# A change to a kernel

A Trainium2 kernel in Tile for eight cores. Each change is traced through the code before it is run; then its result is given, and at the end why.

## The inputs

From the reference program:

~~~python
D_MODEL = 1024
BATCH = 1
SEQ = 256
DEPTH = 1
DEC_BATCH = 1
DEC_SEQ = 2048
PAST_LEN = 128
CONV_WIDTH = D_MODEL // 2
CONV_GROUPS = 8
CONV_TAPS = 3
N_HEADS = 8
QK_NOPE_DIM = 64
QK_ROPE_DIM = 32
V_HEAD_DIM = 64
ATTN_WIDTH = N_HEADS * V_HEAD_DIM
Q_LORA_RANK = 384
KV_LORA_RANK = 256
MIX_WIDTH = CONV_WIDTH + ATTN_WIDTH
ROPE_THETA = 10000.0
Q_BLOCK = 128
NORM_EPS = 1e-6
SPLIT_SIZES = (CONV_WIDTH, CONV_WIDTH, CONV_WIDTH, CONV_WIDTH,
               Q_LORA_RANK, KV_LORA_RANK, QK_ROPE_DIM, ATTN_WIDTH)
IN_WIDTH = 4 * CONV_WIDTH + Q_LORA_RANK + KV_LORA_RANK + QK_ROPE_DIM + ATTN_WIDTH
kernel_name = "hymba_shortconv_mla_sandwich_encoder"
_drawn_inputs = setup_float32
def setup_float32(seed: int = 0) -> dict:
    key = jax.random.key(0)
    ks = jax.random.split(key, 12)
    f32 = jnp.float32
    nrm = lambda k, shp, scale: (jax.random.normal(k, shp, f32) * scale)
    return {
        "x_prompt": nrm(ks[0], (BATCH, SEQ, D_MODEL), 1.0),
        "x_sample": nrm(ks[1], (DEC_BATCH, DEC_SEQ, D_MODEL), 1.0),
        "norm_pre": 1.0 + nrm(ks[2], (DEPTH, D_MODEL), 0.02),
        "w_in": nrm(ks[3], (DEPTH, D_MODEL, IN_WIDTH), D_MODEL ** -0.5),
        "conv_w": nrm(ks[4], (DEPTH, CONV_TAPS, CONV_WIDTH), CONV_TAPS ** -0.5),
        "q_norm": 1.0 + nrm(ks[5], (DEPTH, Q_LORA_RANK), 0.02),
        "w_uq": nrm(ks[6], (DEPTH, Q_LORA_RANK, N_HEADS * (QK_NOPE_DIM + QK_ROPE_DIM)), Q_LORA_RANK ** -0.5),
        "kv_norm": 1.0 + nrm(ks[7], (DEPTH, KV_LORA_RANK), 0.02),
        "w_ukv": nrm(ks[8], (DEPTH, KV_LORA_RANK, N_HEADS * (QK_NOPE_DIM + V_HEAD_DIM)), KV_LORA_RANK ** -0.5),
        "w_out": nrm(ks[9], (DEPTH, MIX_WIDTH, D_MODEL), MIX_WIDTH ** -0.5),
        "norm_post": 1.0 + nrm(ks[10], (DEPTH, D_MODEL), 0.02),
    }
def setup_float32(seed=0):
    import zlib
    import numpy as np
    out = dict(_drawn_inputs(seed))
    spreads = {}
    factors = {'q_norm': 8.0, 'kv_norm': 8.0, 'norm_post': 4.123}
    for name, (base, spread) in spreads.items():
        noise = np.random.default_rng([zlib.crc32(name.encode()), seed]).standard_normal(out[name].shape)
        drawn = base * np.exp(spread * noise) if base else spread * noise
        out[name] = __import__('jax').numpy.asarray(drawn.astype(out[name].dtype))
    for name, factor in factors.items():
        out[name] = (out[name] * factor).astype(out[name].dtype)
    return out
def setup_inputs():
    return {k: jnp.asarray(v).astype(jnp.bfloat16) for k, v in setup_float32(0).items()}
~~~

## The kernel

This version passes the check below. Lines that stand in the diff are not repeated here, as marked.

~~~python
import math
import numpy as np
import concourse.bass as bass
import concourse.tile as tile
from concourse.libnrt import PhysicalAddress, get_dma_mask_from_physical, logical_to_physical_core_id
from concourse import mybir
F32 = mybir.dt.float32
F16 = mybir.dt.float16
BF = mybir.dt.bfloat16
AF = mybir.ActivationFunctionType
ALU = mybir.AluOpType
AX = mybir.AxisListType
ENG = mybir.EngineType
D = 1024
NT = 292
NK = 290
PO = 258
H = 8
EPS = 1e-6
GROUPS = [list(range(8))]
def input_shard_spec():
    return {}
def _tables():
    inv = 1.0 / (10000.0 ** (np.arange(0, 32, 2, dtype=np.float32) / 32.0))
    tab = np.ones((8, 128, 2 * NT + 1), np.float32)
    for r in range(8):
        pos = np.zeros(NT, np.float32)
        pos[1:257] = r * 256 + np.arange(256)
        pos[259:291] = r * 32 + np.arange(32)
        ang = (pos[None, :] * inv[:, None].astype(np.float32)).astype(np.float32)
        c, s = np.cos(ang), np.sin(ang)
        for j in range(4):
            tab[r, 32 * j : 32 * j + 32, 0:NT] = np.concatenate([c, c])
            tab[r, 32 * j : 32 * j + 32, NT : 2 * NT] = np.concatenate([-s, s])
        if r == 0:
            tab[r, 35, 2 * NT] = 0.0
            tab[r, 1, 2 * NT] = 0.0
        if r == 7:
            tab[r, 0, 2 * NT] = 0.0
            tab[r, 34, 2 * NT] = 0.0
    return tab
# ... lines 42 to 48 stand in the diff
        tc.psum_pool(name="ps", bufs=1) as ps,
        tc.manual_schedule(engines={ENG.PE, ENG.Activation, ENG.DVE, ENG.Pool, ENG.SP}),
    ):
        _body(tc, nc, ins, outs, tab_d, fold_d, cst, wk, ps)
def _body(tc, nc, ins, outs, tab_d, fold_d, cst, wk, ps):
    xs, xp = ins["x_sample"], ins["x_prompt"]
    w_in, w_uq, w_ukv, w_out = ins["w_in"], ins["w_uq"], ins["w_ukv"], ins["w_out"]
    y_p, y_s = outs
    state = {}
    def S():
        return ps.tile([128, 2, 512], F32, name="pS", tag="S", bufs=2)
    def Tt(dt=F32, shape=None):
# ... lines 61 to 70 stand in the diff
    ident_b = cst.tile([128, 128], BF, name="ident_b")
    warm = cst.tile([128, 512], BF, name="warm", tag="cv")
    ones256 = cst.tile([128, 128], BF, name="ones256")
    ones128 = cst.tile([128, 128], BF, name="ones128")
    lnc = cst.tile([128, 1], F32, name="lnc")
    def wtile(n, name):
        return cst.tile([128, 8, n], BF, name=name, tag=name)
    wkv, wql = wtile(288, "wkv"), wtile(384, "wql")
    wza, wzc, wu, wc, wb = (wtile(512, nm) for nm in ("wza", "wzc", "wu", "wc", "wb"))
    wukv = cst.tile([128, 2, 1024], BF, name="wukv", tag="wukv")
    wuq = cst.tile([128, 3, 768], BF, name="wuq", tag="wuq")
    wo = cst.tile([128, 8, D], BF, name="wo")
# ... lines 83 to 89 stand in the diff
    nc.gpsimd.dma_start(rows[11:13, :], ins["kv_norm"][0].rearrange("(k p) -> k p", p=128))
    nc.gpsimd.dma_start(rows[13:25, :], ins["conv_w"][0].rearrange("t (k p) -> (t k) p", p=128))
    pid = nc.partition_id([ENG.SP])
    pid_a = nc.partition_id([ENG.Activation])
# ... lines 94 to 111 stand in the diff
        nc.sync.dma_start(gpo[32 * j : 32 * j + 32, :], ins["norm_post"][0][js].partition_broadcast(32))
    nc.gpsimd.memset(ident[:], 0.0)
    nc.gpsimd.affine_select(
        out=ident[:], in_=ident[:], compare_op=ALU.not_equal, fill=1.0, base=0, pattern=[[-1, 128]], channel_multiplier=1
    )
    nc.vector.tensor_copy(ident_b[:], ident[:])
# ... lines 118 to 124 stand in the diff
    sqkv = cst.tile([128, 2, NT], BF, name="sqkv")
    wkp = cst.tile([128, 8, 128], BF, name="wkp", tag="wkp")
    wk_c = cst.tile([128, 2, 512], BF, name="wk_c")
    wqn = cst.tile([128, 3, 512], BF, name="wqn", tag="wqn")
# ... lines 129 to 135 stand in the diff
    nc.gpsimd.tensor_copy(wkp[:, :, 32:48], wkv[:, :, 272:288])
    nc.gpsimd.tensor_copy(wkp[:, :, 48:64], wkv[:, :, 256:272])
    for k in range(2):
        nc.gpsimd.tensor_copy(
            wk_c[:, k, :].rearrange("p (h d) -> p h d", d=64),
            wukv[:, k, :].rearrange("p (h e) -> p h e", e=128)[:, :, 0:64],
        )
    for k in range(3):
        src = wuq[:, k, :].rearrange("p (h e) -> p h e", e=96)
        pe = wqp[:, k, 0, :].rearrange("p (h e) -> p h e", e=32)
        sw = wqp[:, k, 1, :].rearrange("p (h e) -> p h e", e=32)
        nc.gpsimd.tensor_copy(pe, src[:, :, 64:96])
        nc.gpsimd.tensor_copy(sw[:, :, 0:16], src[:, :, 80:96])
        nc.gpsimd.tensor_copy(sw[:, :, 16:32], src[:, :, 64:80])
    for k in range(3):
        src = wuq[:, k, :].rearrange("p (h e) -> p h e", e=96)
        nc.gpsimd.tensor_copy(wqn[:, k, :].rearrange("p (h d) -> p h d", d=64), src[:, :, 0:64])
    pw = M(1)
    def spin(n):
        for _ in range(n):
            nc.tensor.matmul(pw[:], warm[:, 0:128], warm[:], start=True, stop=True)
    hT = cst.tile([128, 8, NT], F16, name="hT", tag="hT")
    scal = cst.tile([128, 25], F32, name="scal")
    sq_junk = cst.tile([128, D], BF, name="sq_junk")
    sq_junk2 = cst.tile([128, D], BF, name="sq_junk2", tag="gz")
    ss3 = [cst.tile([128, 1], F32, name=f"ssx{i}") for i in range(3)]
    ln3 = [cst.tile([128, 1], F32, name=f"lnx{i}") for i in range(3)]
    rs3 = [cst.tile([128, 1], F32, name=f"rsx{i}") for i in range(3)]
    dg3 = [cst.tile([128, 128], F16, name=f"dg{i}", tag=f"y{i}0") for i in range(3)]
    sizes = (128, 128, 36)
    def x_rstd(i):
        n = sizes[i]
        nc.scalar.activation(ln3[i][:n, :], ss3[i][:n, :], AF.Ln, scale=1.0 / D, bias=EPS)
        nc.scalar.activation(rs3[i][:n, :], ln3[i][:n, :], AF.Exp, scale=-0.5)
    def x_sq(i):
        n = sizes[i]
# ... lines 172 to 180 stand in the diff
        for k in range(8):
            nc.tensor.matmul(
                pt[:, k, 0:n], x_sb[i][:n, k * 128 : (k + 1) * 128], dg3[i][:n, :n], start=True, stop=True
            )
        return pt
# ... lines 186 to 191 stand in the diff
    nc.vector.scalar_tensor_tensor(
        sq_junk2[:], x_sb[1][:], 1.0, x_sb[1][:], ALU.mult, ALU.mult, accum_out=ss3[1][:]
    )
# ... lines 195 to 217 stand in the diff
    def proj2(w, jj):
        p = S()
        for e in range(2):
            proj(p[:, e, 0:NT], w, 2 * jj + e)
        return p
    rk = cst.tile([128, NT], F32, name="rk")
    mq = cst.tile([128, NT], F32, name="mq")
    latq = cst.tile([128, 3, NT], F16, name="latq")
    sqq = cst.tile([128, 3, NT], BF, name="sqq")
# ... lines 227 to 251 stand in the diff
    def k_up(jj):
        pk = S()
        for j2 in range(2):
# ... lines 255 to 267 stand in the diff
            nc.tensor.matmul(
                p[:, :], latkv[:, k, o : o + 128],
                wukv[:, k, :].rearrange("p (h e) -> p h e", e=128)[:, :, 64:128],
                start=(k == 0), stop=(k == 1),
            )
    k_up(0)
    k_up(1)
    KTa = cst.tile([97, 8, H, NK], F16, name="KTa")
    Va = cst.tile([128, 8, 2, H, 65], BF, name="Va")
    Vpa = cst.tile([128, 2, H, 65], BF, name="Vpa")
    gather = tc.collective(replica_groups=GROUPS, shared_outs=[KTa[:], Va[:], Vpa[:]], sems=2)
    cc = gather.__enter__()
    n = cc.remote_dma_broadcast_einops(
        KTa[:].rearrange("p r h t -> p r (h t)"), KT[:].rearrange("p h t -> p (h t)"),
        remote_sem=cc.sems[0], repeat="R p f -> S p R f",
    )
    wload(nc.gpsimd, wu, 0, 512)
    pqs.append(M(0)[:, 0:NT])
    proj(pqs[2], wql, 2)
    nc.scalar.activation(sqq[:, 2, :], pqs[2], AF.Square)
    pza = S()
    proj(pza[:, 0, 0:NT], wza, 0)
    pssq = M(1)
    for k in range(3):
        nc.tensor.matmul(pssq[:, 0:NT], ones128[:], sqq[:, k, :], start=(k == 0), stop=(k == 2))
    nc.scalar.activation(mq[:], pssq[:, 0:NT], AF.Ln, bias=3 * EPS)
    nc.scalar.activation(mq[:], mq[:], AF.Exp, scale=-0.5, bias=lnc[:, 0:1])
    for k in range(3):
        nc.vector.scalar_tensor_tensor(
            latq[:, k, :], pqs[k], scal[:, 8 + k : 9 + k], mq[:], ALU.mult, ALU.mult
        )
    proj(pza[:, 1, 0:NT], wza, 1)
    gz = cst.tile([128, 4, NT], BF, name="gz", tag="gz")
    gc = cst.tile([128, 4, NT], BF, name="gc")
    nc.scalar.activation(gz[:, 0:2, :], pza[:, :, 0:NT], AF.Silu)
    QT = cst.tile([97, H, NK], F16, name="QT")
    rab = cst.tile([128, 2, 2, NT], F16, name="rab", tag="rab")
    ra, rb = rab[:, 0], rab[:, 1]
    mixT = cst.tile([128, 8, NK], BF, name="mixT")
    tap = cst.tile([128, 3, NK], F32, name="tap", tag="wqp")
    cu = cst.tile([128, 4, NT], BF, name="cu", tag="wkp")
    cv = cst.tile([128, 4, NK], BF, name="cv", tag="cv")
    u_sb = cst.tile([128, 4, NT], BF, name="u_sb")
    def q_pe(e, dst, t0):
        p = S()
        for j in range(2):
            for k in range(3):
                nc.tensor.matmul(
                    p[:, j, 0:NT], wqp[:, k, e, j * 128 : j * 128 + 128], latq[:, k, :], start=(k == 0), stop=(k == 2)
                )
        nc.vector.tensor_tensor(
# ... lines 319 to 335 stand in the diff
    def conv_u(j):
        p = Tt()
        proj(p[:, 0:NT], wu, j)
        nc.scalar.activation(u_sb[:, j, :], p[:, 0:NT], AF.Copy)
    def conv_c(j):
        p = S()
        proj(p[:, 0, 0:NT], wc, j)
        wt = [scal[:, 13 + 4 * t + j : 14 + 4 * t + j] for t in range(3)]
        nc.vector.tensor_tensor(cu[:, j, :], p[:, 0, 0:NT], u_sb[:, j, :], ALU.mult)
        for t in range(3):
            nc.gpsimd.tensor_scalar_mul(tap[:, t, :], cu[:, j, t : t + NK], wt[t])
        nc.gpsimd.tensor_add(tap[:, 0, :], tap[:, 0, :], tap[:, 1, :])
        nc.gpsimd.tensor_add(tap[:, 0, :], tap[:, 0, :], tap[:, 2, :])
        nc.gpsimd.tensor_mul(cv[:, j, :], tap[:, 0, :], gc[:, j, 1 : 1 + NK])
    def conv_b(j):
        p = S()
        proj(p[:, 0, 0:NT], wb, j)
        nc.vector.tensor_tensor(mixT[:, j, :], p[:, 0, 1 : 1 + NK], cv[:, j, :], ALU.mult)
    gate(wza, gz, 1)
    q_pe(0, ra, 0)
    q_pe(1, rb, NT)
    for h in range(H):
        sl = slice(32 * (h % 4), 32 * (h % 4) + 32)
        (nc.vector if h < 4 else nc.gpsimd).tensor_tensor(
            QT[64:96, h, :], ra[sl, h // 4, 1 : 1 + NK], rb[sl, h // 4, 1 : 1 + NK], ALU.add
        )
    pv0, pv1, pv2 = M(0), M(1), Tt()
    v_up(0, pv0)
    v_up(1, pv1)
    v_up(2, pv2)
    nc.scalar.activation(V[:, 0, :, 0:64], pv0[:, :].rearrange("p (h d) -> p h d", d=64), AF.Copy)
    nc.scalar.activation(V[:, 1, :, 0:64], pv1[:, :].rearrange("p (h d) -> p h d", d=64), AF.Copy)
    nc.vector.tensor_copy(Vp[:, :, 0:64], pv2[0:32, :].rearrange("p (h d) -> p h d", d=64))
    m = cc.remote_dma_broadcast_einops(
        Va[:].rearrange("p r b h d -> p r (b h d)"), V[:].rearrange("p b h d -> p (b h d)"),
        remote_sem=cc.sems[1], repeat="R p f -> S p R f",
    )
    m += cc.remote_dma_broadcast_einops(
        Vpa[:].rearrange("p a h d -> p a (h d)"), Vp[:].rearrange("p h d -> p (h d)"),
        remote_sem=cc.sems[1], repeat="R (a p) f -> S (R p) a f", sizes={"a": 2},
    )
    wload(nc.gpsimd, wc, 1024, 1536)
    wload(nc.gpsimd, wb, 512, 1024)
    nc.gpsimd.dma_start(wo[:], w_out[0].rearrange("(k p) c -> p k c", p=128))
    nc.gpsimd.dma_start(gpost[:], ins["norm_post"][0].partition_broadcast(128))
    cc.wait_inc(cc.sems[0], n, acquire=[KTa[:]])
    cc.wait_inc(cc.sems[1], m, acquire=[Va[:], Vpa[:]])
    gather.__exit__(None, None, None)
    q_nope(0)
    q_nope(1)
# ... lines 386 to 394 stand in the diff
    PTs = [PTa[:, 0], PTa[:, 1], PTb[:]]
# ... lines 396 to 412 stand in the diff
        if c == 1:
            nm = wk.tile([128, 1], F16, name="nm", bufs=4)
# ... lines 415 to 462 stand in the diff
        nc.gpsimd.tensor_copy(
            KTp[:, a, :, :].rearrange("p h (r t) -> p h r t", t=16),
            KTa[:, :, :, PO + a * 16 : PO + a * 16 + 16].rearrange("p r h t -> p h r t"),
        )
    pst = {}
    def p_s():
        p = S()[:, 0]
        for h in range(H):
            nc.tensor.matmul(
                p[(h % 4) * 32 : (h % 4) * 32 + 32, (h // 4) * 256 : (h // 4) * 256 + 256],
                QT[0:96, h, PO : PO + 32], KTa[0:96, :, h, PO : PO + 32],
                start=True, stop=True, tile_position=(0, (h % 4) * 32), skip_group_check=True,
            )
        nm = cst.tile([128, 2], F16, name="nmp")
        nc.vector.tensor_reduce(nm[:], p.rearrange("p (g k) -> p g k", g=2), AX.X, ALU.max, negate=True)
        pst["nm"] = nm
    def p_row():
        pm = Tt()
        for g in range(2):
            nc.tensor.matmul(
                pm[:, g * 128 : g * 128 + 128], pst["nm"][:, g : g + 1].to_broadcast([128, 128]), ident[:],
                start=True, stop=True,
            )
        nc.scalar.activation(
            QT[96:97, :, PO : PO + 32], pm[96:97, 0:256].rearrange("p (h q) -> p h q", q=32), AF.Copy
        )
    def p_st():
        p = Tt()
        for a in range(2):
            for h in range(H):
                i = a * 8 + h
                nc.tensor.matmul(
                    p[:, i * 32 : i * 32 + 32], KTp[0:97, a, h, :],
                    QT[0:97, h, PO : PO + 32], start=True, stop=True,
                )
        ptp = cst.tile([128, 16, 32], BF, name="ptp")
        nc.scalar.activation(ptp[:], p[:].rearrange("p (k q) -> p k q", q=32), AF.Exp)
        pst["pt"] = ptp
    def p_pv():
        p = S()
        for h in range(H):
            for a in range(2):
                nc.tensor.matmul(
                    p[0:32, h // 4, (h % 4) * 65 : (h % 4) * 65 + 65], pst["pt"][:, a * 8 + h, :],
                    Vpa[:, a, h, :], start=(a == 0), stop=(a == 1),
                )
        rc = cst.tile([32, 2, 4], F32, name="rcp")
        ov = p[0:32, :, 0:260].rearrange("p g (h d) -> p g h d", d=65)
        nc.vector.reciprocal(rc[:], ov[:, :, :, 64])
        for g in range(2):
            nc.vector.tensor_tensor(
                att_p[:, g * 256 : g * 256 + 256].rearrange("p (h d) -> p h d", d=64),
                ov[:, g, :, 0:64], rc[:, g, :].unsqueeze(2).to_broadcast([32, 4, 64]), ALU.mult,
            )
    def p_t():
        pm = ps.tile([128, 4, 32], BF, name="pA", tag="S", bufs=2)
        for c in range(4):
            nc.tensor.transpose(pm[:, c, :], att_p[:, c * 128 : (c + 1) * 128], ident_b[0:32, 0:32])
# ... lines 521 to 560 stand in the diff
            for j in range(4):
                nc.tensor.matmul(
                    p[32 * j : 32 * j + 32, :], mixT[:, k, PO : PO + 32], wo[:, k, 256 * j : 256 * j + 256],
                    start=(k == 0), stop=(k == 7), tile_position=(0, 32 * j), skip_group_check=True,
                )
        ss = wk.tile([128, 1], F32, name="sso0")
        nc.scalar.activation(sq_junk[:, 0:256], p, AF.Square, accum_out=ss[:])
# ... lines 568 to 574 stand in the diff
        nc.scalar.activation(rstd[:], lnv[:], AF.Exp, scale=-0.5)
        t = yt[2][:, 0:256]
        nc.vector.scalar_tensor_tensor(t, pst["po"], rstd[:, 0:1], gpo[:], ALU.mult, ALU.mult)
        nc.vector.tensor_tensor(Y2[:], t, xpo[:], ALU.add)
    n = len(units)
    extra = {}
    for i, f in enumerate(
        [(conv_u, 2), (conv_c, 0), (conv_u, 3), (conv_c, 1), (conv_b, 0), (conv_c, 2), (conv_b, 1), (conv_c, 3),
         (conv_b, 2), None, (conv_b, 3)]
    ):
        if f:
# ... lines 586 to 593 stand in the diff
        if i + 1 < n and i % 4 != 1:
            row(i + 1)
        if i >= 1:
# ... lines 597 to 606 stand in the diff
        if i + 2 < n:
# ... lines 608 to 622 stand in the diff
    conv_u(0)
    s_pass(1, 0)
    conv_u(1)
    s_pass(1, 1)
# ... lines 627 to 647 stand in the diff
                logical_to_physical_core_id(arm.logical - rank + r, arm.node_id_4, trn_type="TRN2") for r in range(8)
            ]
            masks = [get_dma_mask_from_physical(p, phys[0]) for p in phys]
            if rank == 0:
                inc = sum(bin(m).count("1") for m in masks[1:])
# ... lines 653 to 663 stand in the diff
                            js, ps_ = slice(256 * j, 256 * j + 256), slice(32 * j, 32 * j + 32)
                            store(y_p[0, 0:32, js], Y2[ps_, :])
                            store(y_p[0, 32:256, js].rearrange("(r t) c -> t r c", t=32), Ya2[ps_, :, :])
            else:
# ... lines 668 to 675 stand in the diff
                        dst, src, remote_sem=cc2.sems[sem], pid=pa.pnc, routing_id=pa.rid, dma_engine_mask=masks[rank]
                    )
~~~

## The check

Each version is built for the chip and then run in the instruction-level simulator with its race detector on. The run must end, and the outputs must be finite and agree with the reference within bounds. A version can fail by a data race, a semaphore race, a deadlock, NaN or inf, wrong values, a read of memory that it has not written, or a refusal by the build. The simulator fills memory that was never written with NaN and refuses most reads of bytes that still belong to an earlier tile. Tile gives a tile its slot at its first write; tiles of one tag take their slots in the order in which the code first writes them, while other ready work may be reordered; a deadlock over slots is found when the kernel is built.

## Change 1, to the kernel above

~~~diff
--- before.py
+++ after.py
@@ -42,7 +42,8 @@
 def kernel(tc: tile.TileContext, ins: dict, outs: list) -> None:
     nc = tc.nc
     tab_d = nc.inline_tensor(_tables(), name="rope_tab")
-    fold_d = nc.inline_tensor(np.tile(np.eye(32, dtype=np.float32), (4, 4)), name="fold32")
+    fold_np = np.stack([np.tile(np.eye(32), (4, 4)), np.tile(np.eye(64), (2, 2))], axis=1).astype(np.float32)
+    fold_d = nc.inline_tensor(fold_np, name="fold")
     with (
         tc.sbuf_pool(name="cst", bufs=1) as cst,
         tc.sbuf_pool(name="wk", bufs=2) as wk,
@@ -61,10 +62,11 @@
         return ps.tile(shape or [128, 512], dt, name="pT", tag="T", bufs=2)
     def M(j, dt=F32, shape=None):
         return ps.tile(shape or [128, 512], dt, name=f"pM{j}", tag=f"M{j}")
-    x_sb = [cst.tile([128, D], BF, name=f"x{i}") for i in range(3)]
+    x_sb = [cst.tile([128, D], BF, name=f"x{i}", tag=f"x{i}") for i in range(3)]
     xpo = cst.tile([128, 256], BF, name="xpo")
     gpo = cst.tile([128, 256], BF, name="gpo")
-    fold = cst.tile([128, 128], F32, name="fold")
+    fold = cst.tile([128, 2, 128], F32, name="fold")
+    gpq = cst.tile([128, 512], BF, name="gpq")
     rows = cst.tile([25, 128], BF, name="rows")
     tab = cst.tile([128, 2 * NT + 1], F32, name="tab")
     ident = cst.tile([128, 128], F16, name="ident")
@@ -83,7 +85,9 @@
     gpost = cst.tile([128, D], BF, name="gpost")
     def wload(eng, t, c0, c1):
         eng.dma_start(t[:], w_in[0, :, c0:c1].rearrange("(k p) c -> p k c", p=128))
+    KT = cst.tile([97, H, NK], F16, name="KT")
     nc.vector.memset(warm[:], 0.0)
+    nc.vector.memset(KT[96:97, :, :], 1.0)
     nc.scalar.preload_act_table_set("natural_log_exp_and_others")
     nc.gpsimd.dma_start(rows[0:8, :], ins["norm_pre"][0].rearrange("(k p) -> k p", p=128))
     nc.gpsimd.dma_start(rows[8:11, :], ins["q_norm"][0].rearrange("(k p) -> k p", p=128))
@@ -94,18 +98,18 @@
     nc.sync.dma_start(x_sb[0][:], xs[0, bass.ds(pid * 256, 128), :])
     nc.scalar.dma_start(x_sb[1][:], xs[0, bass.ds(pid_a * 256 + 128, 128), :])
     nc.sync.dma_start(x_sb[2][2:34, :], xp[0, bass.ds(pid * 32, 32), :])
-    wload(nc.scalar, wkv, 2432, 2720)
-    nc.sync.dma_start(x_sb[2][0:1, :], xs[0, bass.ds((pid * 256 + 256) % 2048, 1), :])
-    nc.sync.dma_start(x_sb[2][35:36, :], xs[0, bass.ds((pid * 256 + 2047) % 2048, 1), :])
+    nc.scalar.dma_start(x_sb[2][0:1, :], xs[0, bass.ds((pid_a * 256 + 256) % 2048, 1), :])
     nc.sync.dma_start(x_sb[2][1:2, :], xp[0, bass.ds((pid * 32 + 255) % 256, 1), :])
+    nc.scalar.dma_start(x_sb[2][35:36, :], xs[0, bass.ds((pid_a * 256 + 2047) % 2048, 1), :])
     nc.sync.dma_start(x_sb[2][34:35, :], xp[0, bass.ds((pid * 32 + 32) % 256, 1), :])
+    wload(nc.sync, wkv, 2432, 2720)
     nc.sync.dma_start(tab[:], tab_d[bass.ds(pid, 1), :, :].rearrange("o p t -> (o p) t"))
     nc.sync.dma_start(wukv[:], w_ukv[0].rearrange("(k p) c -> p k c", p=128))
     wload(nc.sync, wql, 2048, 2432)
     nc.sync.dma_start(wuq[:], w_uq[0].rearrange("(k p) c -> p k c", p=128))
     wload(nc.sync, wza, 2720, 3232)
     wload(nc.sync, wzc, 1536, 2048)
-    nc.sync.dma_start(fold[:], fold_d[:, :])
+    nc.sync.dma_start(fold[:], fold_d[:, :, :])
     for j in range(4):
         js = slice(256 * j, 256 * j + 256)
         nc.sync.dma_start(xpo[32 * j : 32 * j + 32, :], xp[0, bass.ds(pid * 32, 32), js])
@@ -118,7 +122,6 @@
     nc.vector.memset(ones256[:], 1.0 / 256)
     nc.vector.memset(ones128[:], 1.0 / 128)
     nc.vector.memset(lnc[:], 0.5 * math.log(3.0) - 0.5 * math.log(96.0))
-    KT = cst.tile([97, H, NK], F16, name="KT")
     V = cst.tile([128, 2, H, 65], BF, name="V")
     Vp = cst.tile([32, H, 65], BF, name="Vp")
     latkv = cst.tile([128, 2, 388], F16, name="latkv")
@@ -129,7 +132,6 @@
     wqp = cst.tile([128, 3, 2, 256], BF, name="wqp", tag="wqp")
     nc.vector.memset(latkv[:, :, NT:388], 0.0)
     nc.gpsimd.memset(wkp[:, :, 64:128], 0.0)
-    nc.gpsimd.memset(KT[96:97, :, :], 1.0)
     nc.gpsimd.memset(V[:, :, :, 64:65], 1.0)
     nc.gpsimd.memset(Vp[:, :, 64:65], 1.0)
     nc.gpsimd.tensor_copy(wkp[:, :, 0:32], wkv[:, :, 256:288])
@@ -172,9 +174,8 @@
         nc.scalar.activation(sq_junk[:n, :], x_sb[i][:n, :], AF.Square, accum_out=ss3[i][:n, :])
     def x_diag(i):
         n = sizes[i]
-        if i == 2:
-            nc.vector.tensor_mul(rs3[i][:n, :], rs3[i][:n, :], tab[:n, 2 * NT : 2 * NT + 1])
-        nc.vector.tensor_scalar_mul(dg3[i][:n, :n], ident[:n, :n], rs3[i][:n, 0:1])
+        src = identm if i == 2 else ident
+        nc.scalar.activation(dg3[i][:n, :n], src[:n, :n], AF.Copy, scale=rs3[i][:n, 0:1])
     def x_t(i):
         n = sizes[i]
         pt = S()[:].rearrange("p a (b t) -> p (a b) t", t=128)
@@ -186,6 +187,7 @@
     def g_mul(dst, src, k0, k1):
         gb = scal[:, k0:k1].unsqueeze(2)
         nc.vector.tensor_tensor(dst, src, gb.to_broadcast(list(dst.shape)), ALU.mult)
+    identm = cst.tile([128, 36], F16, name="identm")
     spin(10)
     pr = M(0, BF, [128, 32])
     nc.tensor.transpose(pr[:, 0:25], rows[:, :], ident_b[0:25, 0:25])
@@ -195,23 +197,28 @@
     nc.vector.tensor_copy(scal[:], pr[:, 0:25])
     x_sq(0)
     x_rstd(0)
+    x_diag(0)
     x_rstd(1)
-    x_diag(0)
+    x_diag(1)
+    x_sq(2)
+    x_rstd(2)
     pt = x_t(0)
     spin(2)
-    x_diag(1)
-    g_mul(hT[:, :, 1:129], pt, 0, 8)
+    g_mul(hT[:, 0:4, 1:129], pt[:, 0:4, :], 0, 4)
+    g_mul(hT[:, 4:8, 1:129], pt[:, 4:8, :], 4, 8)
     pt = x_t(1)
     spin(3)
-    x_sq(2)
-    x_rstd(2)
+    g_mul(hT[:, 0:4, 129:257], pt[:, 0:4, :], 0, 4)
+    g_mul(hT[:, 4:8, 129:257], pt[:, 4:8, :], 4, 8)
+    xq2 = cst.tile([128, 2, 512], BF, name="xq2", tag="x1")
+    xq = [xq2[:, 0], xq2[:, 1]]
+    for e in range(2):
+        es, eq = slice(512 * e, 512 * e + 512), slice(64 * e, 64 * e + 64)
+        for j in range(2):
+            nc.sync.dma_start(xq[j][eq, :], xs[0, bass.ds(pid * 256 + 128 + 64 * j, 64), es])
+        nc.sync.dma_start(gpq[eq, :], ins["norm_post"][0][es].partition_broadcast(64))
+    nc.vector.tensor_scalar_mul(identm[0:36, :], ident[0:36, 0:36], tab[0:36, 2 * NT : 2 * NT + 1])
     x_diag(2)
-    g_mul(hT[:, 0:4, 129:257], pt[:, 0:4, :], 0, 4)
-    for k in range(4, 8):
-        nc.scalar.activation(hT[:, k, 129:257], pt[:, k, :], AF.Copy, scale=scal[:, k : k + 1])
-    pt = x_t(2)
-    g_mul(hT[:, :, 257:292], pt[:, :, 0:35], 0, 8)
-    g_mul(hT[:, :, 0:1], pt[:, :, 35:36], 0, 8)
     def proj(out, w, c):
         for k in range(8):
             nc.tensor.matmul(out, w[:, k, c * 128 : (c + 1) * 128], hT[:, k, :], start=(k == 0), stop=(k == 7))
@@ -227,25 +234,35 @@
     kr = cst.tile([32, 2, NT], F32, name="kr")
     kpe = cst.tile([32, NT], F16, name="kpe")
     pkv = S()
-    for k in range(2):
-        proj(pkv[:, k, 0:NT], wkv, k)
-    nc.scalar.activation(sqkv[:], pkv[:, :, 0:NT], AF.Square)
+    def proj_kv(c, t0, t1):
+        for k in range(8):
+            nc.tensor.matmul(
+                pkv[:, c, t0:t1], wkv[:, k, c * 128 : (c + 1) * 128], hT[:, k, t0:t1], start=(k == 0), stop=(k == 7)
+            )
+    proj_kv(0, 1, 257)
+    pt = x_t(2)
+    g_mul(hT[:, :, 257:292], pt[:, :, 0:35], 0, 8)
+    g_mul(hT[:, :, 0:1], pt[:, :, 35:36], 0, 8)
+    proj_kv(1, 1, 257)
+    proj_kv(0, 257, NT)
+    proj_kv(1, 257, NT)
+    nc.scalar.activation(sqkv[:, :, 1:NT], pkv[:, :, 1:NT], AF.Square)
     pkp = M(0)
     proj(pkp[:, 0:NT], wkp, 0)
     nc.vector.tensor_tensor(kr[:, 0, :], pkp[0:32, 0:NT], tab[0:32, 0:NT], ALU.mult)
     nc.vector.tensor_tensor(kr[:, 1, :], pkp[32:64, 0:NT], tab[32:64, NT : 2 * NT], ALU.mult)
     pss = M(1)
     for k in range(2):
-        nc.tensor.matmul(pss[:, 0:NT], ones256[:], sqkv[:, k, :], start=(k == 0), stop=(k == 1))
-    nc.scalar.activation(rk[:], pss[:, 0:NT], AF.Ln, bias=EPS)
-    nc.scalar.activation(rk[:], rk[:], AF.Exp, scale=-0.5)
+        nc.tensor.matmul(pss[:, 1:NT], ones256[:], sqkv[:, k, 1:NT], start=(k == 0), stop=(k == 1))
+    nc.scalar.activation(rk[:, 1:NT], pss[:, 1:NT], AF.Ln, bias=EPS)
+    nc.scalar.activation(rk[:, 1:NT], rk[:, 1:NT], AF.Exp, scale=-0.5)
     pqs = [Tt()[:, 0:NT], Tt()[:, 0:NT]]
     for k in range(2):
         proj(pqs[k], wql, k)
         nc.scalar.activation(sqq[:, k, :], pqs[k], AF.Square)
     for k in range(2):
         nc.vector.scalar_tensor_tensor(
-            latkv[:, k, 0:NT], pkv[:, k, 0:NT], scal[:, 11 + k : 12 + k], rk[:], ALU.mult, ALU.mult
+            latkv[:, k, 1:NT], pkv[:, k, 1:NT], scal[:, 11 + k : 12 + k], rk[:, 1:NT], ALU.mult, ALU.mult
         )
     nc.vector.tensor_tensor(kpe[:], kr[:, 0, :], kr[:, 1, :], ALU.add)
     nc.vector.tensor_copy(KT[64:96, :, :], kpe[:, 1 : 1 + NK].unsqueeze(1).to_broadcast([32, H, NK]))
@@ -255,13 +272,16 @@
             j = 2 * jj + j2
             for k in range(2):
                 nc.tensor.matmul(
-                    pk[:, j2, 0:NT], wk_c[:, k, j * 128 : (j + 1) * 128], latkv[:, k, 0:NT],
+                    pk[:, j2, 1:NT], wk_c[:, k, j * 128 : (j + 1) * 128], latkv[:, k, 1:NT],
                     start=(k == 0), stop=(k == 1),
                 )
-        for e in range(2):
-            sl = slice(64 * e, 64 * e + 64)
-            nc.vector.tensor_copy(KT[0:64, 4 * jj + e, :], pk[sl, 0, 1 : 1 + NK])
-            nc.scalar.activation(KT[0:64, 4 * jj + 2 + e, :], pk[sl, 1, 1 : 1 + NK], AF.Copy)
+        for j2 in range(2):
+            for e in range(2):
+                dst, src = KT[0:64, 4 * jj + 2 * j2 + e, :], pk[64 * e : 64 * e + 64, j2, 1 : 1 + NK]
+                if jj:
+                    nc.scalar.activation(dst, src, AF.Copy)
+                else:
+                    nc.vector.tensor_copy(dst, src)
     def v_up(j, p):
         o = (1, 129, 259)[j]
         for k in range(2):
@@ -319,17 +339,24 @@
             dst, p[:, :, 0:NT], tab[:, t0 : t0 + NT].unsqueeze(1).to_broadcast([128, 2, NT]), ALU.mult
         )
     def q_nope(jj):
-        p = S()
+        if jj:
+            pp = [Tt()[:], Tt()[:]]
+        else:
+            p = S()
+            pp = [p[:, 0], p[:, 1]]
         for j2 in range(2):
             j = 2 * jj + j2
             for k in range(3):
                 nc.tensor.matmul(
-                    p[:, j2, 0:NT], wqn[:, k, j * 128 : j * 128 + 128], latq[:, k, :], start=(k == 0), stop=(k == 2)
-                )
-        for e in range(2):
-            sl = slice(64 * e, 64 * e + 64)
-            nc.vector.tensor_copy(QT[0:64, 4 * jj + e, :], p[sl, 0, 1 : 1 + NK])
-            nc.scalar.activation(QT[0:64, 4 * jj + 2 + e, :], p[sl, 1, 1 : 1 + NK], AF.Copy)
+                    pp[j2][:, 0:NT], wqn[:, k, j * 128 : j * 128 + 128], latq[:, k, :], start=(k == 0), stop=(k == 2)
+                )
+        for j2 in range(2):
+            for e in range(2):
+                dst, src = QT[0:64, 4 * jj + 2 * j2 + e, :], pp[j2][64 * e : 64 * e + 64, 1 : 1 + NK]
+                if jj:
+                    nc.scalar.activation(dst, src, AF.Copy)
+                else:
+                    nc.vector.tensor_copy(dst, src)
     def gate(w, dst, jj):
         p = proj2(w, jj)
         nc.scalar.activation(dst[:, 2 * jj : 2 * jj + 2, :], p[:, :, 0:NT], AF.Silu)
@@ -386,9 +413,12 @@
     gate(wzc, gc, 0)
     gate(wzc, gc, 1)
     nc.scalar.preload_act_table_set("natural_log_exp_and_others")
-    units = [(b, h) for b in range(2) for h in range(H)]
+    units = [[(h, 0, 128, 0)] for h in range(H)]
+    for sub in range(2):
+        for h in (0, 1, 4, 5):
+            units.append([(h + 2 * e, 128 + 64 * sub, 64, 64 * e) for e in range(2)])
     att_all = cst.tile([128, 3, 512], BF, name="att_all", tag="wukv")
-    att = [att_all[:, 0], att_all[:, 1]]
+    att = [att_all[:, 0, 0:256], att_all[:, 0, 256:512], att_all[:, 1, 0:256], att_all[:, 1, 256:512]]
     att_p = att_all[0:32, 2]
     PTa = cst.tile([128, 2, 16, 128], BF, name="PTa", tag="wza")
     PTb = cst.tile([128, 16, 128], BF, name="PTb", tag="wql")
@@ -396,17 +426,17 @@
     PT = {}
     om = [M(j) for j in range(2)]
     def s_pass(i, c):
-        b, h = units[i]
         if c == 0:
             state[i] = wk.tile([128, 2], F32, name="nm2", bufs=4)
         nm2 = state[i]
         p = S()
         for e in range(2):
             r = 4 * c + 2 * e
-            nc.tensor.matmul(
-                p[:, e, :], QT[0:96, h, b * 128 : b * 128 + 128], KTa[0:96, r : r + 2, h, 0:256],
-                start=True, stop=True,
-            )
+            for h, q, nq, o in units[i]:
+                nc.tensor.matmul(
+                    p[o : o + nq, e, :], QT[0:96, h, q : q + nq], KTa[0:96, r : r + 2, h, 0:256],
+                    start=True, stop=True, tile_position=(0, o), skip_group_check=True,
+                )
         nc.vector.tensor_reduce(
             nm2[:, c : c + 1], p[:].rearrange("p a b -> p (a b)"), AX.X, ALU.max, negate=True
         )
@@ -415,48 +445,56 @@
             nc.vector.tensor_tensor(nm[:], nm2[:, 0:1], nm2[:, 1:2], ALU.min)
             state[i] = nm
     def row(i):
-        b, h = units[i]
+        h, q, nq, _ = units[i][0]
+        nh = len(units[i])
         pm = om[1 - (max(i - 2, 0) // 4) % 2][:, 384:512]
         nc.tensor.matmul(pm, state[i][:, 0:1].to_broadcast([128, 128]), ident[:], start=True, stop=True)
-        nc.scalar.activation(QT[96:97, h, b * 128 : b * 128 + 128], pm[96:97, :], AF.Copy)
+        nc.scalar.activation(
+            QT[96:97, h : h + 2 * nh - 1 : 2, q : q + nq], pm[96:97, :].rearrange("p (h q) -> p h q", q=nq), AF.Copy
+        )
     def st_pass(i, c):
-        b, h = units[i]
         pt = PTs[i % 3]
         PT[i] = pt
         p = Tt()
         for e in range(4):
             kt = 4 * c + e
             r, hf = kt // 2, kt % 2
-            nc.tensor.matmul(
-                p[:, e * 128 : e * 128 + 128], KTa[0:97, r, h, hf * 128 : hf * 128 + 128],
-                QT[0:97, h, b * 128 : b * 128 + 128], start=True, stop=True,
-            )
+            for h, q, nq, o in units[i]:
+                nc.tensor.matmul(
+                    p[:, e * 128 + o : e * 128 + o + nq], KTa[0:97, r, h, hf * 128 : hf * 128 + 128],
+                    QT[0:97, h, q : q + nq], start=True, stop=True,
+                )
         nc.scalar.activation(
             pt[:, 4 * c : 4 * c + 4, :], p[:].rearrange("p (k q) -> p k q", q=128), AF.Exp
         )
     def pv(i, half):
-        b, h = units[i]
-        hh = h % 4
-        o, pt = om[(i // 4) % 2][:, 0:260].rearrange("p (h d) -> p h d", d=65), PT[i]
+        g, hh = i // 4, i % 4
+        ob, pt = om[g % 2][:, 0:260].rearrange("p (h d) -> p h d", d=65), PT[i]
         for kt in range(8 * half, 8 * half + 8):
-            nc.tensor.matmul(
-                o[:, hh, :], pt[:, kt, :], Va[:, kt // 2, kt % 2, h, :], start=(kt == 0), stop=(kt == 15)
-            )
+            for h, q, nq, o in units[i]:
+                nc.tensor.matmul(
+                    ob[o : o + nq, hh, :], pt[:, kt, o : o + nq], Va[:, kt // 2, kt % 2, h, :],
+                    start=(kt == 0), stop=(kt == 15), tile_position=(0, o), skip_group_check=True,
+                )
         if hh == 3 and half == 1:
             rc = wk.tile([128, 4], F32, name="rc")
-            nc.vector.reciprocal(rc[:], o[:, :, 64])
+            nc.vector.reciprocal(rc[:], ob[:, :, 64])
             nc.vector.tensor_tensor(
-                att[b][:, (h - 3) * 64 : (h + 1) * 64].rearrange("p (h d) -> p h d", d=64),
-                o[:, :, 0:64], rc[:].unsqueeze(2).to_broadcast([128, 4, 64]), ALU.mult,
+                att[g].rearrange("p (h d) -> p h d", d=64),
+                ob[:, :, 0:64], rc[:].unsqueeze(2).to_broadcast([128, 4, 64]), ALU.mult,
             )
-    def att_t(b, g):
-        pm = ps.tile([128, 2, 128], BF, name="pA", tag="T" if (b, g) == (1, 1) else "S", bufs=2)
+    def att_t(g):
+        pm = ps.tile([128, 2, 128], BF, name="pA", tag="T" if g == 3 else "S", bufs=2)
         for e in range(2):
-            c = 2 * g + e
-            nc.tensor.transpose(pm[:, e, :], att[b][:, c * 128 : (c + 1) * 128], ident_b[:])
+            nc.tensor.transpose(pm[:, e, :], att[g][:, e * 128 : (e + 1) * 128], ident_b[:])
+        if g < 2:
+            ms, qs, gs, src = slice(4 + 2 * g, 6 + 2 * g), slice(0, 128), slice(1, 129), pm[:]
+        else:
+            ms, q = slice(4, 8), 128 + 64 * (g - 2)
+            qs, gs = slice(q, q + 64), slice(q + 1, q + 65)
+            src = pm[:].rearrange("p e (x q) -> p (e x) q", q=64)
         nc.vector.tensor_tensor(
-            mixT[:, 4 + 2 * g : 6 + 2 * g, b * 128 : b * 128 + 128], pm[:],
-            gz[:, 2 * g : 2 * g + 2, 1 + b * 128 : 129 + b * 128], ALU.mult,
+            mixT[:, ms, qs], src, gz[:, ms.start - 4 : ms.stop - 4, gs], ALU.mult
         )
     KTp = cst.tile([97, 2, H, 128], F16, name="KTp", tag="wuq")
     for a in range(2):
@@ -521,40 +559,62 @@
         nc.vector.tensor_tensor(
             mixT[:, 4:8, PO : PO + 32], pm[:], gz[:, :, PO + 1 : PO + 33], ALU.mult
         )
-    Y = [[cst.tile([128, 512], BF, name=f"Y{i}{e}", tag=f"y{i}{e}") for e in range(2)] for i in range(2)]
+    Y0 = [cst.tile([128, 512], BF, name=f"Y0{e}", tag=f"y{e}0") for e in range(2)]
+    Yq = [cst.tile([128, 512], BF, name=f"Yq{e}", tag=f"yq{e}") for e in range(2)]
     Y2 = cst.tile([128, 256], BF, name="Y2", tag="y20")
-    Ya = [
-        [cst.tile([128, 8, 512], BF, name=f"Ya{i}{e}", tag=(("wu", "wc"), ("wb", "wzc"))[i][e]) for e in range(2)]
-        for i in range(2)
-    ]
+    Ya0 = [cst.tile([128, 8, 512], BF, name=f"Ya0{e}", tag=("wu", "wc")[e]) for e in range(2)]
+    Yaq = [cst.tile([128, 8, 512], BF, name=f"Yaq{e}", tag=("wb", "wzc")[e]) for e in range(2)]
     Ya2 = cst.tile([128, 7, 256], BF, name="Ya2", tag="wkv")
-    po = {}
     yt = [cst.tile([128, D], BF, name=f"yt{i}", tag=("wqn", "wqp", "rab")[i]) for i in range(3)]
-    def out_mm(i, e, ks):
-        if i not in po:
+    p0 = []
+    def out_mm(e):
+        if e == 0:
             p = S()
-            po[i] = [p[:, 0], p[:, 1]]
-        for k in ks:
+            p0.extend([p[:, 0], p[:, 1]])
+        for k in range(8):
             nc.tensor.matmul(
-                po[i][e], mixT[:, k, i * 128 : i * 128 + 128], wo[:, k, e * 512 : e * 512 + 512],
-                start=(k == 0), stop=(k == 7),
+                p0[e], mixT[:, k, 0:128], wo[:, k, e * 512 : e * 512 + 512], start=(k == 0), stop=(k == 7)
             )
-    def out_norm(i, w):
-        p = po[i]
+    def out_norm():
         ss = [wk.tile([128, 1], F32, name=f"sso{e}") for e in range(2)]
         bias = wk.tile([128, 1], F32, name="bias")
         lnv = wk.tile([128, 1], F32, name="lnv")
         rstd = wk.tile([128, 1], F32, name="rstd")
         for e in range(2):
-            nc.scalar.activation(sq_junk[:, e * 512 : e * 512 + 512], p[e], AF.Square, accum_out=ss[e][:])
+            nc.scalar.activation(sq_junk[:, e * 512 : e * 512 + 512], p0[e], AF.Square, accum_out=ss[e][:])
         nc.vector.tensor_scalar(bias[:], ss[0][:], 1.0 / D, EPS, ALU.mult, ALU.add)
         nc.scalar.activation(lnv[:], ss[1][:], AF.Ln, scale=1.0 / D, bias=bias[:, 0:1])
         nc.scalar.activation(rstd[:], lnv[:], AF.Exp, scale=-0.5)
-        t = yt[i]
-        for c in range(0, D, w):
-            cs, e, es = slice(c, c + w), c // 512, slice(c % 512, c % 512 + w)
-            nc.vector.scalar_tensor_tensor(t[:, cs], p[e][:, es], rstd[:, 0:1], gpost[:, cs], ALU.mult, ALU.mult)
-            nc.vector.tensor_tensor(Y[i][e][:, es], t[:, cs], x_sb[i][:, cs], ALU.add)
+        for e in range(2):
+            t, es = yt[0][:, e * 512 : e * 512 + 512], slice(e * 512, e * 512 + 512)
+            nc.vector.scalar_tensor_tensor(t, p0[e], rstd[:, 0:1], gpost[:, es], ALU.mult, ALU.mult)
+            nc.vector.tensor_tensor(Y0[e][:], t, x_sb[0][:, es], ALU.add)
+    pq = {}
+    def q_mm(j, ks):
+        if j not in pq:
+            pq[j] = S()[:, 0]
+        for k in ks:
+            for e in range(2):
+                nc.tensor.matmul(
+                    pq[j][64 * e : 64 * e + 64, :], mixT[:, k, 128 + 64 * j : 192 + 64 * j],
+                    wo[:, k, e * 512 : e * 512 + 512],
+                    start=(k == 0), stop=(k == 7), tile_position=(0, 64 * e), skip_group_check=True,
+                )
+    def q_sq(j):
+        ss = wk.tile([128, 1], F32, name="ssq")
+        nc.scalar.activation(sq_junk[:, 512 * j : 512 * j + 512], pq[j], AF.Square, accum_out=ss[:])
+        pst["ssq"] = ss
+    def q_norm(j):
+        pf = Tt()
+        nc.tensor.matmul(pf[:, 0:1], fold[:, 1, :], pst["ssq"][:], start=True, stop=True)
+        lnv = wk.tile([128, 1], F32, name="lnv")
+        rstd = wk.tile([128, 1], F32, name="rstd")
+        nc.scalar.activation(lnv[:], pf[:, 0:1], AF.Ln, scale=1.0 / D, bias=EPS)
+        nc.scalar.activation(rstd[:], lnv[:], AF.Exp, scale=-0.5)
+        for c in range(0, 512, 256):
+            t, cs = yt[1][:, 512 * j + c : 512 * j + c + 256], slice(c, c + 256)
+            nc.vector.scalar_tensor_tensor(t, pq[j][:, cs], rstd[:, 0:1], gpq[:, cs], ALU.mult, ALU.mult)
+            nc.vector.tensor_tensor(Yq[j][:, cs], t, xq[j][:, cs], ALU.add)
     def p_out():
         p = S()[:, 0, 0:256]
         for k in range(8):
@@ -568,7 +628,7 @@
         pst["po"], pst["ss"] = p, ss
     def p_norm():
         pf = Tt()
-        nc.tensor.matmul(pf[:, 0:1], fold[:], pst["ss"][:], start=True, stop=True)
+        nc.tensor.matmul(pf[:, 0:1], fold[:, 0, :], pst["ss"][:], start=True, stop=True)
         lnv = wk.tile([128, 1], F32, name="lnv")
         rstd = wk.tile([128, 1], F32, name="rstd")
         nc.scalar.activation(lnv[:], pf[:, 0:1], AF.Ln, scale=1.0 / D, bias=EPS)
@@ -586,8 +646,6 @@
             extra[i] = f
     def unit(i):
         st_pass(i, 0)
-        if i == n - 1:
-            out_norm(0, 512)
         if i + 2 < n:
             s_pass(i + 2, 0)
         st_pass(i, 1)
@@ -597,10 +655,8 @@
             pv(i - 1, 0)
         if i in extra:
             extra[i][0](extra[i][1])
-        if i == n - 2:
-            out_mm(0, 1, range(8))
-        if i == n - 1:
-            out_mm(1, 0, range(4))
+        for f in late.get((i, 0), ()):
+            f()
         st_pass(i, 2)
         if i + 1 < n and i % 4 == 1:
             row(i + 1)
@@ -608,15 +664,19 @@
             s_pass(i + 2, 1)
         if i >= 1:
             pv(i - 1, 1)
+        for f in late.get((i, 1), ()):
+            f()
         st_pass(i, 3)
-        if i == n - 3:
-            out_mm(0, 0, range(8))
-        if i == n - 1:
-            out_mm(1, 1, range(4))
         if i in (5, 9, 13):
-            att_t(units[i - 2][0], units[i - 2][1] // 4)
+            att_t(i // 4 - 1)
         for f in prompt.get(i, ()):
             f()
+    late = {
+        (n - 2, 0): [lambda: out_mm(0)],
+        (n - 2, 1): [lambda: out_mm(1)],
+        (n - 1, 0): [out_norm, lambda: q_mm(0, range(4))],
+        (n - 1, 1): [lambda: q_mm(0, range(4, 8)), lambda: q_sq(0)],
+    }
     prompt = {4: [p_s], 5: [p_row], 6: [p_st], 7: [p_pv], 8: [p_t], 11: [p_out], 12: [p_norm]}
     s_pass(0, 0)
     s_pass(0, 1)
@@ -627,21 +687,23 @@
     row(0)
     for i in range(12):
         unit(i)
-    shared = [t[:] for y in Ya for t in y] + [Ya2[:]]
-    with tc.collective(replica_groups=GROUPS, shared_outs=shared, sems=7) as cc2:
+    shared = [t[:] for t in Ya0 + Yaq] + [Ya2[:]]
+    with tc.collective(replica_groups=GROUPS, shared_outs=shared, sems=6) as cc2:
         for i in range(12, n):
             unit(i)
         pv(n - 1, 0)
+        q_norm(0)
         pv(n - 1, 1)
-        for e in range(2):
-            out_mm(1, e, (4, 5))
-        att_t(1, 1)
-        for e in range(2):
-            out_mm(1, e, (6, 7))
-        out_norm(1, 256)
+        q_mm(1, (0, 1))
+        att_t(3)
+        q_mm(1, (2, 3))
+        q_mm(1, range(4, 8))
+        q_sq(1)
+        q_norm(1)
         ys = y_s[0].rearrange("(r b p) d -> b p r d", b=2, p=128)
+        yq = y_s[0].rearrange("(r g q) (e c) -> g e q r c", g=4, q=64, e=2)
         store = nc.sync.dma_start
-        pieces = [(2, 0, 256, 0), (0, 0, 512, 1), (0, 512, 512, 2)] + [(1, 256 * q, 256, 3 + q) for q in range(4)]
+        pieces = [(3, 0, 256, 0), (0, 0, 512, 1), (0, 512, 512, 2), (1, 0, 512, 3), (2, 0, 256, 4), (2, 256, 256, 5)]
         for arm in tc.SwitchCoreId([ENG.Pool, ENG.SP]):
             rank = arm.logical % 8
             phys = [
@@ -653,11 +715,18 @@
                 cc2.wait_entry_barrier(synchronizes=shared)
                 for i, c, w, sem in pieces:
                     es = slice(c % 512, c % 512 + w)
-                    if i < 2:
-                        store(ys[i, :, 0, c : c + w], Y[i][c // 512][:, es])
-                        dst = Ya[i][c // 512][:, 0:7, es]
+                    if i == 0:
+                        store(ys[i, :, 0, c : c + w], Y0[c // 512][:, es])
+                        dst = Ya0[c // 512][:, 0:7, es]
                         cc2.wait_inc(cc2.sems[sem], inc, acquire=[dst])
                         store(ys[i, :, 1:8, c : c + w], dst)
+                    elif i < 3:
+                        for e in range(2):
+                            store(yq[1 + i, e, :, 0, es], Yq[i - 1][64 * e : 64 * e + 64, es])
+                        dst = Yaq[i - 1][:, 0:7, es]
+                        cc2.wait_inc(cc2.sems[sem], inc, acquire=[dst])
+                        for e in range(2):
+                            store(yq[1 + i, e, :, 1:8, es], Yaq[i - 1][64 * e : 64 * e + 64, 0:7, es])
                     else:
                         cc2.wait_inc(cc2.sems[sem], inc, acquire=[Ya2[:]])
                         for j in range(4):
@@ -668,8 +737,10 @@
                 pa = PhysicalAddress.from_phys(phys[0], node_id=arm.node_id_4)
                 for i, c, w, sem in pieces:
                     es = slice(c % 512, c % 512 + w)
-                    if i < 2:
-                        dst, src = Ya[i][c // 512][:, rank - 1, es], Y[i][c // 512][:, es]
+                    if i == 0:
+                        dst, src = Ya0[c // 512][:, rank - 1, es], Y0[c // 512][:, es]
+                    elif i < 3:
+                        dst, src = Yaq[i - 1][:, rank - 1, es], Yq[i - 1][:, es]
                     else:
                         dst, src = Ya2[:, rank - 1, :], Y2[:]
                     cc2.remote_dma(
~~~

### Trace

1. The diff in order.
 - `fold_d` becomes [128,2,128]; `fold` grows 512 B, `gpq` adds 1024 B, `x_sb` gets tags x0–x2.
 - `KT` and its row-96 memset move up, to DVE. Halo rows 0 and 35 move to the ACT queue, `wkv` to SP.
 - `identm` is new; `x_diag` moves to ACT. `xq2` takes tag x1.
 - `proj_kv` splits columns; column 0 is dropped in `sqkv`, `rk`, `latkv`.
 - `k_up` and `q_nope` change evacuation engines; `q_nope(1)` uses tag T.
 - `units` pair two heads for queries 128–255; `s_pass`, `row`, `st_pass`, `pv`, `att_t` follow.
 - `Y0`, `Yq`, `Ya0`, `Yaq`, `q_mm`, `q_sq`, `q_norm`, `late` are new; 6 semaphores and six pieces.

2. Loads. `x_sb[2]` rows 0, 1, 2–33, 34 and 35 are all still loaded, on two queues, to disjoint partitions. Row 0 uses `pid_a`, the Activation register, on the ACT queue. `x_sq(2)` reads 36 rows, and Tile generates its waits.

3. `xq2` in the slot of `x_sb[1]`: is x1 read later? Its readers are the square on DVE and `x_t(1)`, both earlier in the code. The old `out_norm(1)` reader is gone; the new one reads `x_sb[0]`. Both tiles are 2048 B. For e=0, partitions 0–63 hold columns 0–511 and for e=1, 64–127 hold 512–1023, rows 128+64j on. `gpq` is filled alike, so every byte is written.

4. `identm`: the name is bound before `x_diag(0)` is called, and the tile is written on DVE before `x_diag(2)`. The mask column is nonzero except rows 0, 1, 34, 35 on the end ranks, all within 36. Diagonal times mask times rstd equals the old product.

5. `pkv = S()` is called before `x_t(2)`, and its first write also precedes. S slots: x_t(0) A, x_t(1) B, pkv A, x_t(2) B, each after the earlier `g_mul` reads. `proj_kv(0,1,257)` reads hT 1–256, written by four `g_mul`s. Then `proj_kv(0,257,NT)` opens a second group in the same bank with start. By the Trainium skill's PSUM page, that clears bits and not data, and the first group has stopped, so columns 1–256 survive.

6. Column 0: who still reads it? `k_up` reads 1:NT; `v_up` reads from 1, 129 and 259, the last to 386, with NT:388 zeroed. `kpe` and KT reads are 1:291. `kr` comes from the full `proj` of `wkp`, after hT column 0 is written. No unwritten read remains.

7. `k_up`: head 4jj+2·j2+e from bank j2, half e; the old code gave the same heads. `q_nope(1)`: two T tiles written in turn; `pv2` in T is read by the DVE copy earlier in program order, so its slot frees.

8. Units: 0–7 single heads; 8–11 are (0,2),(1,3),(4,6),(5,7) at query 128; 12–15 the same at 192. `s_pass` for unit 8 writes partitions 0–63 with head 0 and 64–127 with head 2, column positions 0 and 64, row position 0. Both are quadrant pairs, so each start clears only its own quadrants. The reduce covers 128 written partitions.

9. `row(8)`: column o+q of `pm` holds its unit's maximum; slice 0:3:2 is heads 0 and 2, matching (h q) with q=64. For a single head, h:h+1:2 has one entry. `row` starts clear a whole bank: could that hit a `pv` in progress? In unit 5, `pv(4)` uses om[1], and row(6) uses om[1-(4//4)]=om[0]. In unit 13, `pv(12)` uses om[1] and row(14) om[0]. It stays opposite.

10. `st_pass` fills columns e*128+o of one bank, single-shot groups. `pv` interleaves two accumulations, on partitions 0–63 and 64–127. Different quadrants of a bank are independent by the same PSUM page. Another unit's columns were finished before the next start.

11. `att_t(2)`: att columns hold hh 0–3, partition half x. Transposed block e, half x gives heads (0,1),(2,3),(4,5),(6,7) for (e,x)=(0,0),(0,1),(1,0),(1,1), which are mixT rows 4,5,6,7. The gate slice q+1:q+65 agrees. Calls at units 5, 9, 13 give g=0, 1, 2, each after its last `pv`.

12. `out_mm` at unit 14 needs mixT 0:128, complete after unit 10 (`conv_b(3)`) and `att_t(1)`. `q_mm(0)` at 15 needs `att_t(2)` from 13. `q_mm(1)` runs k 0–3 around `att_t(3)`, then 4–7.

13. Slots at the end: `p0` in one S slot, `pq[0]` in the other, `pq[1]` waits for `p0`'s readers in `out_norm`, which depend on no later PE work. `q_norm` and `att_t(3)` use T, whose earlier tiles are drained by ACT exponentials. No cycle appears. `fold[:,1,:]` sums partitions p and p+64, both halves of one row's squares.

14. Pieces: semaphores 0–5, one DMA per sender per piece, so `inc` over seven senders matches. i=1 goes to g=2 (rows 128–191), i=2 to g=3. es selects 0:512, then 0:256 and 256:512. Source [128,w] and destination [128,w] agree; stores of [64,7,w] match `yq[...,1:8,es]`.

15. Space, 32-byte rounded, per partition. Before `KT`: 94080, with `wo` 16384 and the weight tags. Through `hT`: 120224. Through `identm`, with y and yq tags: 129728. Through `kpe`: 138560. KTa 37120, Va 16640, Vpa 2080: 194400. gc, QT, rab, mixT, u_sb: 210688. ptp, nmp, rcp: 211776. `wk` adds about 704: 212480. The Trainium skill's usable space is about 208 KiB, here taken as about 212,800. It fits by about 350 B, a narrow margin.

16. Engine rules: ACT Copy takes a [P,1] scale; new DVE ops have one PSUM input at most, and two SBUF inputs start at partition 0. Nothing on GpSimd touches PSUM.

17. Weighing: no fault is found. The riskiest access is the interleaved `pv` pair, closed by quadrant-separate `tile_position=(0, o)`; the SBUF total is the remaining doubt. The forecast is a pass.

Verdict before the run: it passes the check (chance of passing: 80 in 100).

### Result

The version passed the check.

## Why change 1 passed

A near version deadlocked:

~~~text
concourse.bass_interp.DeadlockException: Deadlock detected!
Tile Yq0_578 (needed by I-2037, InstTensorTensor from kernel.py::617) is waiting for a slot of tag 'y10' of pool 'cst' (bufs=1); all of that tag's slots are held by Y01_577.
If the tiles on a line above must be live at the same time, raise bufs= for their tag or give some of them another tag.
Core 0, ins I-2038, InstTensorScalarPtr from kernel.py::616 deadlocked waiting for instruction I-2037, InstTensorTensor from kernel.py::617 to start in instruction I-2038
Core 0, ins I-2039, InstTensorTensor from kernel.py::617 deadlocked waiting for instruction I-2038, InstTensorScalarPtr from kernel.py::616 to complete in instruction I-2039
[cut]
~~~

From that version to this one:

~~~diff
--- before.py
+++ after.py
@@ -561,5 +561,5 @@
         )
     Y0 = [cst.tile([128, 512], BF, name=f"Y0{e}", tag=f"y{e}0") for e in range(2)]
-    Yq = [cst.tile([128, 512], BF, name=f"Yq{e}", tag=("y10", "yq1")[e]) for e in range(2)]
+    Yq = [cst.tile([128, 512], BF, name=f"Yq{e}", tag=f"yq{e}") for e in range(2)]
     Y2 = cst.tile([128, 256], BF, name="Y2", tag="y20")
     Ya0 = [cst.tile([128, 8, 512], BF, name=f"Ya0{e}", tag=("wu", "wc")[e]) for e in range(2)]
~~~

The near version broke at the tags of the last output tiles. `Y0` has `tag=f"y{e}0"`, so Y01 sits in y10, whose only slot `dg3[1]` used long before. `out_norm` writes Y01 in unit n-1 and `q_norm(0)` writes `Yq[0]` soon after, but Y01 is not finished then: its readers, `store(ys[i, :, 0, c : c + w], Y0[c // 512][:, es])` and the sends with `Y0[c // 512][:, es]` as source, stand in the arms of the SwitchCoreId at the end.

The near version gave `Yq[0]` the tag "y10". Its message names exactly that: Yq0_578 is waiting for a slot of tag 'y10', bufs=1, held by Y01_577. The rule in the message is that tiles alive together need more bufs or different tags. The same arms also read `Yq[i - 1]`, so Yq0 waits for readers of Y01 that come in one block with readers of Yq0. That last link is likely; the printed part of the message names only the slot and the DVE instructions behind it.

Here `tag=f"yq{e}"` gives Yq0 its own slot, so it can be written while Y01 waits to be sent.

It costs 1024 B per partition. The printed tiles then come to about 212480 B against about 212,800, and the build accepted the version.

On a chip. No chip run of this version is shown, and a pass in the simulator leaves that open.

The trace in hindsight. The forecast was right. Two phrases are inexact, without effect on the forecast. In step 9, `pm` holds the negated maximum of each head's query. In step 13, not all earlier T tiles are drained by exponentials: the two before `q_norm(1)` are the `pf` of `q_norm(0)`, read by the ACT Ln, and the `pm` of `att_t(3)`, read on DVE. The other printed steps hold. The outcome rested on the absence of faults in steps 2 to 16, but the place where the near version broke was not tested: step 13 looked for a cycle only among the S and T slots of PSUM, and the tags y00, y10, yq0 and yq1 appear only in the byte count of step 15. Step 17 therefore named the `pv` pair as the riskiest access. Recounted, the sums of step 15 hold: 94080, 120224, 129728, 138560, 194400, 210688, 211776 and 704 for `wk`, which leaves about 350 B. That count rested on the printed tiles; the accepted build settles the doubt about the SBUF total. The run also settles the column split of `pkv` and the paired units in the simulator.

To carry over. When a change adds output tiles beside others that wait to be sent in a closing block, check for each shared tag with bufs=1 that the earlier tile's last reader, sends and stores included, comes before the new tile's first write.
